# A change to a kernel

A Trainium2 kernel in raw Bass. Each change is traced through the code before it is run; then its result is given, and at the end why.

## The inputs

From the reference program:

~~~python
D_MODEL = 2048
BATCH = 1
SEQ = 256
DEPTH = 2
CHUNK = 64
EPS = 1e-6
N_BRANCH = 3
BRANCH_WIDTH = D_MODEL // 2
S5_WIDTH = BRANCH_WIDTH
S5_GROUP = 16
S5_GROUPS = S5_WIDTH // S5_GROUP
S5_STATE = 64
S5_BLOCK = 128
SSD_INNER = BRANCH_WIDTH
SSD_HEAD_DIM = 64
SSD_HEADS = SSD_INNER // SSD_HEAD_DIM
SSD_GROUPS = 2
SSD_STATE = 128
SSD_CONV = 4
SSD_CONV_DIM = SSD_INNER + 2 * SSD_GROUPS * SSD_STATE
ATT_HEAD_DIM = 64
ATT_HEADS = BRANCH_WIDTH // ATT_HEAD_DIM
ATT_KV_HEADS = 4
ATT_REP = ATT_HEADS // ATT_KV_HEADS
ATT_WIDTH = ATT_HEADS * ATT_HEAD_DIM
ATT_KV_WIDTH = ATT_KV_HEADS * ATT_HEAD_DIM
WINDOW = 128
WINDOW_CHUNKS = WINDOW // CHUNK
ROT_DIM = ATT_HEAD_DIM // 4
ROPE_THETA = 500000.0
IN_SIZES = (S5_WIDTH, S5_WIDTH, SSD_INNER, SSD_CONV_DIM, SSD_HEADS,
            ATT_WIDTH, ATT_KV_WIDTH, ATT_KV_WIDTH, ATT_WIDTH, N_BRANCH * D_MODEL)
D_IN = sum(IN_SIZES)
kernel_name = "hybrid_s5_ssd_swa_gated_trunk"
~~~

The reference program's inputs, by name, type and shape:

~~~text
x: float32 [1, 256, 2048]
norm_w: float32 [2, 2048]
w_in: float32 [2, 2048, 13328]
s5_a_re: float32 [2, 64, 64]
s5_a_im: float32 [2, 64, 64]
s5_b_re: float32 [2, 64, 64, 16]
s5_b_im: float32 [2, 64, 64, 16]
s5_c_re: float32 [2, 64, 16, 64]
s5_c_im: float32 [2, 64, 16, 64]
s5_d: float32 [2, 1024]
s5_log_dt: float32 [2, 64]
s5_w_glu: float32 [2, 1024, 1024]
s5_b_glu: float32 [2, 1024]
ssd_conv_w: float32 [2, 4, 1536]
ssd_conv_b: float32 [2, 1536]
ssd_dt_bias: float32 [2, 16]
ssd_a_log: float32 [2, 16]
ssd_d: float32 [2, 16]
ssd_norm_w: float32 [2, 1024]
att_q_norm: float32 [2, 64]
att_k_norm: float32 [2, 64]
att_sinks: float32 [2, 16]
w_branch: float32 [2, 3, 1024, 2048]
w_out: float32 [2, 2048, 2048]
~~~

## The kernel

This version passes the check below. Parts that the changes do not touch are left out, as marked.

~~~python
import math
from contextlib import ExitStack
import numpy as np
import concourse.bass as bass
from concourse import mybir
F32 = mybir.dt.float32
F32R = mybir.dt.float32r
ALU = mybir.AluOpType
ACT = mybir.ActivationFunctionType
AX = mybir.AxisListType
P = 128
D_MODEL, TOK, DEPTH = 2048, 256, 2
# ... lines 13 to 31 left out
U, SG, Z, XS, Q, AG, BC = 0, 8, 16, 24, 32, 40, 48
# ... lines 33 to 35 left out
for _n, _w in (("a_re", ST), ("a_im", ST), ("log_dt", ST), ("s5_d", BT), ("b_glu", BT), ("conv", 12 * 5),
               ("ssd_norm", BT), ("ssd_d", BT), ("q_norm", 1), ("k_norm", 1), ("dt_bias", 16), ("a_log", 16),
# ... lines 38 to 43 left out
for _n, _w in (("tri", TOK), ("strict", P), ("ident", P), ("ones", P), ("blk", P), ("rot", P), ("amask", 384),
               ("cos", TOK), ("sin", TOK), ("iota", TOK), ("bmask", 8), ("pick", 16), ("half_pi", 1), ("eps", 1)):
# ... lines 46 to 55 left out
def constants():
# ... lines 57 to 65 left out
    put("blk", (k[:, None] // HD) == (k[None, :] // HD))
    rot = np.zeros((P, P))
    half = HD // 8
    for h in (0, HD):
        for i in range(half):
            rot[h + half + i, h + i] = -1.0
            rot[h + i, h + half + i] = 1.0
    put("rot", rot)
# ... lines 74 to 82 left out
    cos, sin = np.ones((P, TOK)), np.zeros((P, TOK))
    for h in (0, HD):
        for i in range(half):
            for r in (h + i, h + half + i):
                cos[r], sin[r] = np.cos(ang[:, i]), np.sin(ang[:, i])
    put("cos", cos)
    put("sin", sin)
# ... lines 90 to 98 left out
    def mark(self, ins, name):
        self.seen.append(name)
        ins.then_inc(self.sem, 1)
        return ins
# ... lines 103 to 107 left out
def program(nc, x, norm_w, params, consts, bdense, stream, xs_out, order):
    with ExitStack() as ctx:
        def sem(name):
            return ctx.enter_context(nc.semaphore(name))
# ... lines 112 to 115 left out
        def sb(name, shape, dt=F32):
            n = 4
            for d in shape[1:]:
                n *= d
            o = top[0]
            top[0] += (n + 31) // 32 * 32
            return at(name, shape, dt, o)
# ... lines 123 to 125 left out
        w_hi = sb("w_hi", [P, RAW, PAIR], F32R)
        h_both = sb("h_both", [P, KT, 2, TOK], F32R)
        h_lo, h_hi = h_both[:, :, 0, :], h_both[:, :, 1, :]
        o_proj = top[0]
        proj = sb("proj", [P, NSLOT, TOK])
        ys = at("ys", [P, NSLOT, TOK], F32R, o_proj)
        cst = sb("cst", [P, NCC])
        par = sb("par", [P, NPP])
        nw = sb("nw", [P, DEPTH + 1, KT])
        kt = sb("kt", [P, 2, TOK])
        vt = sb("vt", [P, 2, TOK])
        rstd = sb("rstd", [P, TOK])
        ssum = sb("ssum", [P, TOK])
        rtok = sb("rtok", [P, 2])
        rhalf = sb("rhalf", [P, 2])
        gm = sb("gm", [P, 2, 384])
        s5p = sb("s5p", [P, 4, ST])
        pw = sb("pw", [P, LAG + 1, 2, ST])
        turn_hi = sb("turn_hi", [P, ST], F32R)
# ... lines 145 to 150 stand in the diff
        prod2 = at("prod2", [P, 2, TOK], F32, o_proj + (SG + 4) * TOK * 4)
        state = at("state", [P, 2, 4, CH], F32, o_proj + (SG + 6) * TOK * 4)
        xc = sb("xc", [P, TOK])
        o_tt = top[0]
        tt = sb("tt", [P, TOK])
        xdt = at("xdt", [P, 2, 2, 64], F32, o_tt)
        ex = sb("ex", [P, 2, 384])
        crow = sb("crow", [P, 2, TOK])
        pr = sb("pr", [P, 2, 384])
        pt = sb("pt", [P, 2, 384])
        qn = sb("qn", [P, TOK])
        qh = sb("qh", [P, TOK])
        rq = sb("rq", [P, TOK])
        rv = sb("rv", [P, TOK])
        tq = rq
        tz = sb("tz", [P, TOK])
        kcur = sb("kcur", [P, TOK])
        vcur = sb("vcur", [P, 2, 64])
        gt = sb("gt", [P, 2, WIDE])
# ... lines 170 to 221 left out
        b7 = ctx.enter_context(nc.psum_tensor("b7", [P, 512], F32))
# ... lines 223 to 270 left out
                s = Steps(sem({"P": "pe", "V": "vec", "A": "act", "G": "pool"}[e] + {"L": "_layer", "M": "_mix", "S": "_s5"}[kind]),
                          None if order is None else order[kind + e])
                steps[kind + e] = s
        LP, LV, LA, LG = (steps["L" + e] for e in "PVAG")
        MP, MV, MA, MG = (steps["M" + e] for e in "PVAG")
        SP, SV, SA, SGp = (steps["S" + e] for e in "PVAG")
        def C(name, w=None):
            a, n = CC[name]
            return cst[:, a:a + (w or n)]
        def PR(name, a=0, n=1):
            o = PP[name][0] + a
            return par[:, o:o + n]
        class Where:
# ... lines 284 to 288 left out
            def tile(self, L, I, c):
                for s in (MP, MV, MA, MG):
# ... lines 291 to 294 left out
            def last_tile(self, L):
                for s in (MP, MV, MA, MG, SP, SV, SA, SGp):
                    self.b[s] = self.e.snap((L * 8 + 9) * s.n)
            def wait(self, s, name, back=0):
                self.e.wait_ge(s.sem, self.b[s] + (s.place(name) - back * s.n))
# ... lines 300 to 303 left out
        def _(e):
# ... lines 305 to 318 left out
            with e.Fori(0, DEPTH) as L:
                def s5_in(I, more, weights=True, values=True):
# ... lines 321 to 325 left out
                    for g in range(2):
                        for l in range(LAG):
                            rows = slice(64 * g + 16 * l, 64 * g + 16 * l + 16)
                            if weights:
                                e.dma_start(lam[rows], lscr[LAG - 1 - l, :, g, bass.ds(i * 4, 4), :].rearrange("r j n -> r (j n)").unsqueeze(0)
# ... lines 331 to 414 left out
        def _(e):
# ... lines 416 to 431 left out
            def s5_tile(L, I, more, between):
# ... lines 433 to 435 left out
                SGp.mark(e.tensor_copy(cur5[:, 0:12].rearrange("p (a b) -> p a b", a=3),
                                       s5p[:, 1:4, bass.ds(I * 4 + more * 4, 4)]), "cur")
# ... lines 438 to 443 left out
                chunk = C("iota", CH).unsqueeze(1).broadcast_to([P, 4, CH])
                W.wait(SGp, "cur")
                SGp.mark(e.tensor_tensor(four(tA[:]), chunk, times(cur5[:, 0:4]), ALU.mult), "ta")
                W.wait(SA, "cos", 1)
# ... lines 448 to 463 left out
                c2 = par[:, at_c:at_c + 2 * ST * 16].rearrange("p (r s) -> p r s", r=2)[:, :, bass.ds(i * 64, 64)]
# ... lines 465 to 470 left out
                def power(r):
                    return pw[:, 1:LAG + 1, r, bass.ds(I * 4 + more * 4, 4)].rearrange("p t j -> p j t").unsqueeze(3).broadcast_to([P, 4, LAG, 16])
# ... lines 473 to 497 left out
                SGp.mark(e.tensor_copy(cur5[:, 16:17], par[:, bass.ds(i + PP["s5_d"][0], 1)]), "d")
                between()
                W.wait(SP, "C", 1)
# ... lines 501 to 511 left out
            with e.Fori(0, DEPTH) as L:
# ... lines 513 to 532 left out
                with e.Fori(0, 4) as I:
                    def parameters(c):
# ... lines 535 to 537 left out
                        W.wait(MA, "end", 2)
# ... lines 539 to 542 left out
                        MG.mark(e.tensor_copy(cc[:, 20:24].rearrange("p (b d) -> p b d", b=2), dta[:, 1, :, bass.ds(i * 2, 2)]), "cur1")
                        MG.mark(e.tensor_copy(cc[:, 5:11].rearrange("p (b d) -> p b d", b=3), csb[:, :, bass.ds(i * 2, 2)]), "cur3")
                        MG.mark(e.tensor_copy(cc[:, 24:26], par[:, bass.ds(i * 2 + PP["sinks"][0], 2)]), "cur2a")
                        MG.mark(e.tensor_copy(cc[:, 27:28], par[:, bass.ds(i + PP["ssd_d"][0], 1)]), "cur4a")
                        MG.mark(e.tensor_copy(cc[:, 0:5], par[:, bass.ds(i * 5 + PP["conv"][0], 5)]), "cur5")
# ... lines 548 to 554 left out
                        e.dma_start(crow[:], cscr[bass.ds(i * 2, 2), :].unsqueeze(0).broadcast_to([P, 2, TOK])).then_inc(cs_in, 16)
                    def values(c):
                        cc = cur[:, c, :]
                        W.tile(L, I, c)
                        if c == 0:
                            W.wait(MP, "A3", 1)
# ... lines 561 to 566 left out
                            MG.mark(e.tensor_copy(vcur[:], vt[:, :, bass.ds(I * 64, 64)]), "vcur")
# ... lines 568 to 594 left out
                with e.Fori(0, 4) as I:
                    for j in range(4):
# ... lines 597 to 599 left out
                        e.tensor_tensor(ssum[:], ssum[:], proj[:, bass.ds(I * 4 + (16 + j), 1), :].rearrange("p a b -> p (a b)"),
                                        ALU.add).then_inc(x_sum, 1)
        @block.scalar
        def _(e):
            W = Where(e)
            for s in (LA, MA, SA):
# ... lines 606 to 648 left out
            with e.Fori(0, DEPTH) as L:
                W.layer(L)
                nb = start(L, 0)
                for n in range(16):
                    hi(nb, n + LEAD)
                    if n == 0:
                        inv_sqrt(LA, "rs", rstd[:], sv[:, 1, :], sv[:, 0, :], lambda: W.wait(LV, "rs_v"))
                        e.wait_ge(par_in, e.snap((L + 1) * 16))
                        LA.mark(e.activation(sp[:, 0, :], PR("log_dt", 0, ST), ACT.Exp), "s5_dt")
                        LA.mark(e.activation(sd[:, 6, 0:16], PR("a_log", 0, 16), ACT.Exp), "exp_a")
                        LA.mark(e.activation(bgh[:], PR("b_glu", 0, BT), ACT.Copy, scale=0.5), "bgh")
                        W.wait(LV, "s5_ax")
                        LA.mark(e.activation(sp[:, 2, :], sp[:, 1, :], ACT.Tanh, scale=0.5), "s5_tanh")
                    if n == 1:
                        W.wait(LV, "turn_abs")
                        LA.mark(e.activation(sp[:, 5, :], sp[:, 3, :], ACT.Sin, scale=TWO_PI / 2), "s5_sin")
                        LA.mark(e.activation(sp[:, 6, :], sp[:, 4, :], ACT.Sin, scale=-TWO_PI / 2, bias=C("half_pi")), "s5_cos")
# ... lines 666 to 668 left out
                    if n == 15:
                        W.wait(LP, "cs")
                        LA.mark(e.activation(csr[0:16, :], b7[0:16, 0:TOK], ACT.Copy), "cs_row")
                        LA.mark(e.activation(csb[:, 0:2, :], b7[:, TOK:TOK + 32].rearrange("p (a b) -> p a b", a=2), ACT.Copy, scale=-1.0), "cs_own")
                        LA.mark(e.activation(csb[:, 2, :], b7[:, TOK + 32:TOK + 48], ACT.Copy), "cs_rest")
# ... lines 674 to 688 left out
                    if n == 15:
                        W.wait(LV, "k_fin")
                        e.dma_start(kscr.rearrange("a p t -> p a t"), kt[:]).then_inc(k_out, 16)
                        LA.mark(e.activation(small[:, 12:13], C("half_pi"), ACT.Copy), "prep_end")
                def sines():
                    W.wait(SGp, "frac")
                    W.wait(SV, "q2", 1)
                    SA.mark(e.activation(tab[:, 1, :], tB[:], ACT.Sin, scale=TWO_PI), "sin")
                    SA.mark(e.activation(tab[:, 0, :], tB[:], ACT.Abs), "abs")
                    W.wait(SA, "abs")
                    SA.mark(e.activation(tab[:, 0, :], tab[:, 0, :], ACT.Sin, scale=-TWO_PI, bias=C("half_pi")), "cos")
# ... lines 700 to 719 left out
                with e.Fori(0, 4) as I:
# ... lines 721 to 731 left out
                    for c in range(2):
# ... lines 733 to 735 left out
                        def decay_exp():
                            W.wait(MV, "dd1")
                            MA.mark(e.activation(ex[:], ex[:], ACT.Exp), "ex")
                        def att_exp():
                            W.wait(MV, "es")
                            for h in range(2):
                                for b, (lo_c, hi_c) in enumerate(((0, 128), (128, 384))):
                                    q = 2 * b + h
                                    MA.mark(e.activation(pr[:, h, lo_c:hi_c], pr[:, h, lo_c:hi_c], ACT.Exp, bias=small[:, 4 + q:5 + q],
                                                         accum_out=small[:, 16 + q:17 + q]), f"pe{b}{h}")
                            MA.mark(e.activation(small[:, 20:24], small[:, 20:24], ACT.Exp), "pes")
                        def att_norm():
                            W.wait(MV, "rden")
                            for h in range(2):
                                for b, (lo_c, hi_c) in enumerate(((0, 128), (128, 384))):
                                    q = 28 + 2 * b + h
                                    MA.mark(e.activation(pr[:, h, lo_c:hi_c], pr[:, h, lo_c:hi_c], ACT.Copy, scale=small[:, q:q + 1]), f"pn{b}{h}")
                        def pt_out(h):
                            W.wait(MP, "A2")
                            MA.mark(e.activation(pt[:, h], (b5, b6)[h][:, 0:384], ACT.Copy), f"pt{h}")
                        for t in range(6):
                            s = 6 * c + t
                            if t == 0:
                                W.wait(MV, "qh", 1)
                                MA.mark(e.activation(tq[:], proj[:, bass.ds(i + Q, 1), :], ACT.Square), "q_sq")
                            if t == 4:
                                att_exp()
                                att_norm()
                            if s % QUAD == QUAD - 1:
                                gate(s // QUAD, 0)
                            if t == 1:
                                inv_sqrt(MA, "q", qh[:], rq[:], rv[:], lambda: W.wait(MV, "q_v"))
                            if t == 5:
                                pt_out(0)
                                pt_out(1)
                            if s % QUAD == QUAD - 1:
                                gate(s // QUAD, 1)
                            if t == 1:
                                decay_exp()
                            hi(nb, s + LEAD)
                            if t == 0:
                                W.wait(MV, "conv3")
                                W.wait(MP, "ys", 1)
# ... lines 779 to 790 stand in the diff
                                W.settle()
                                MA.mark(e.activation(ys[:, bass.ds(i + AG, 1), :], proj[:, bass.ds(i + Q, 1), :], ACT.Copy), "end")
                W.last_tile(L)
                W.wait(SV, "s5g2")
                W.wait(MV, "end")
                W.wait(MP, "A3")
                W.wait(SGp, "end")
                W.wait(MG, "end")
                for tok in range(2):
                    e.wait_ge(spilled[tok], e.snap((L + 1) * N_GROUP * 16 + 16))
                nb = start(L, N_SG)
                def sg_tanh(j):
                    if j >= 2:
                        W.wait(LV, f"sg_b{j - 2}")
                    W.wait(LV, "sg_out")
                    LA.mark(e.activation(tsg[:, j % 2], proj[:, SG + 2 * j:SG + 2 * j + 2, :], ACT.Tanh, scale=0.5), f"sg_t{j}")
                def ssd_hi(q):
                    W.wait(LV, f"ssd_w{q}")
# ... lines 809 to 860 left out
                with e.Fori(0, 3) as I:
                    nb = start(L, N_OUT, I, 4)
                    for j in range(4):
# ... lines 864 to 866 left out
                        e.activation(proj[:, bass.ds(I * 4 + (16 + j), 1), :], proj[:, bass.ds(I * 4 + j, 1), :], ACT.Square).then_inc(x_sq, 1)
                    e.dma_start(xs_out[L + 1][:, bass.ds(I * 4, 4), :], proj[:, bass.ds(I * 4, 4), :]).then_inc(x_out, 16)
# ... lines 869 to 886 left out
        def _(e):
# ... lines 888 to 895 left out
            def tt_(out, a, b, op):
                return e.tensor_tensor(out, a, b, op)
# ... lines 898 to 909 left out
            S_A = {LV: LA, MV: MA}
# ... lines 911 to 940 left out
            with e.Fori(0, DEPTH) as L:
                W.layer(L)
                count = [0]
                def chain(ins, name=None):
                    name = name or f"c{count[0]}"
                    count[0] += 1
                    LV.mark(ins, name)
                    W.wait(LV, name)
                def S(k):
                    return sp[:, k, :]
                a_re, a_im = PR("a_re", 0, ST), PR("a_im", 0, ST)
# ... lines 952 to 1009 left out
                c_re = PR("c_re", 0, ST * 16).rearrange("p (j h) -> p j h", h=16)
                c_im = PR("c_im", 0, ST * 16).rearrange("p (j h) -> p j h", h=16)
# ... lines 1012 to 1060 left out
                for n in range(16):
# ... lines 1062 to 1102 left out
                    if n == 6:
                        W.wait(LP, "dt")
                        for t in range(2):
                            LV.mark(tt_(sd[:, 0, t * 16:t * 16 + 16], b6[:, 256 + t * 16:272 + t * 16], PR("dt_bias", 0, 16), ALU.add),
# ... lines 1107 to 1113 left out
                    if 4 <= n < 8:
                        t = n - 4
                        W.wait(LV, f"in{t}")
                        if t >= 2:
                            W.wait(LV, f"bc_silu{t - 2}")
                        conv(bc_dst(t), proj[:, BC + t, :], lambda k, t=t: PR("conv", (8 + t) * 5 + k), LV, f"bc_conv{t}_")
                    if n == 12:
                        dt_softplus()
                    if n == 9:
                        W.wait(LP, "k_ss")
                        LV.mark(e.tensor_scalar(kk[:, 3, :], b7[:], 1.0 / HD, EPS, ALU.mult, ALU.add), "k_v")
                    if n == 10:
                        newton(LV, "k", kk[:, 0, :], kk[:, 1, :], kk[:, 3, :])
                        chain(e.scalar_tensor_tensor(kk[:, 1, :], ktf, PR("k_norm"), kk[:, 0, :], ALU.mult, ALU.mult), "kn")
                    if n == 13:
                        for g in range(2):
                            W.wait(LP, f"G{g}")
                            b = (b4, b5)[g]
                            tri = C("tri", P)
# ... lines 1133 to 1138 stand in the diff
                        chain(tt_(two(kk[:, 3, :]), two(b6[:]), twice(C("sin")), ALU.mult))
                        chain(tt_(ktf, kk[:, 0, :], kk[:, 3, :], ALU.add), "k_fin")
                        chain(e.tensor_scalar(small[:, 9:10], C("half_pi"), 0.0, None, ALU.mult), "prep_end")
                e.wait_ge(in_read, e.snap(L * 34 + 2))
                W.settle()
                def s5_halves(I, more):
                    v = b4[:].rearrange("p (a b) -> p a b", a=2)
                    w2, st2 = prod2[:], state[:].rearrange("p r j c -> p r (j c)")
                    def table(k):
                        return tab[:, k, :].unsqueeze(1).broadcast_to([P, 2, TOK])
                    def taps():
                        W.wait(SP, "KV")
                        W.wait(SP, "C", 1)
                        SV.mark(tt_(kb[:].rearrange("p t (g h) -> p t g h", g=8),
                                    bs[:, 256:256 + LAG * 16].rearrange("p (t h) -> p t h", t=LAG).unsqueeze(2).broadcast_to([P, LAG, 8, 16]),
                                    C("bmask").unsqueeze(1).unsqueeze(3).broadcast_to([P, LAG, 8, 16]), ALU.mult), "kb")
                    def back():
                        W.wait(SA, "cos")
                        W.wait(SV, "sim", 1)
# ... lines 1158 to 1169 left out
                    def forth():
                        W.wait(SV, "wim")
                        W.wait(SP, "C", 1)
# ... lines 1173 to 1178 left out
                    u = flat(proj[:, bass.ds(I + (U + more), 1), :])
                    def out():
                        W.wait(SP, "C")
                        W.wait(SGp, "d")
                        SV.mark(e.scalar_tensor_tensor(y5[:], u, cur5[:, 16:17], ps_s5, ALU.mult, ALU.add), "y5")
                    def gelu_inner():
                        W.wait(SA, "y5sq")
                        SV.mark(e.tensor_scalar(t5[:], t5[:], 0.044715, 1.0, ALU.mult, ALU.add), "g5a")
                        W.wait(SV, "g5a")
                        SV.mark(tt_(t5[:], t5[:], y5[:], ALU.mult), "g5b")
                    def gelu():
                        W.wait(SA, "g5t")
                        SV.mark(e.scalar_tensor_tensor(u.rearrange("p (c l) -> p l c", l=LAG), t5[:].rearrange("p (l c) -> p l c", l=LAG), 1.0,
                                                       y5[:].rearrange("p (l c) -> p l c", l=LAG), ALU.add, ALU.mult), "s5g2")
                    return taps, back, inputs, scan, forth, states, out, gelu_inner, gelu
                with e.Fori(0, 4) as I:
# ... lines 1195 to 1197 left out
                    taps, back, inputs, scan, forth, states, out, gelu_inner, gelu = s5_halves(I, 0)
                    for s in range(8):
                        to = flat(proj[:, bass.ds(I * 8 + (16 + s), 1), :])
# ... lines 1201 to 1214 left out
                        if s == 6:
                            gelu_inner()
                        if s == 7:
                            gelu()
                e.wait_ge(lo_done, e.snap(L * N_LAYER + N_GATE + LEAD + RAW))
                W.settle()
                with e.Fori(0, 4) as I:
# ... lines 1222 to 1224 left out
                    taps, back, inputs, scan, forth, states, out, gelu_inner, gelu = s5_halves(I, 4)
                    for c in range(2):
# ... lines 1227 to 1229 left out
                        def slot(k):
                            return flat(proj[:, bass.ds(i + k, 1), :])
                        def decays():
                            e.wait_ge(cs_in, turn_in + 16 * c)
                            W.wait(MG, "cur3")
                            W.wait(MP, "ys", 1)
# ... lines 1236 to 1240 left out
                        def st_make():
                            W.wait(MA, "ex")
                            MV.mark(tt_(ex[:], ex[:], gm[:, bass.ds(I // 2, 1), :].broadcast_to([P, 2, 384]), ALU.mult), "ST")
                        def att_scores():
                            W.wait(MP, "A1")
                            for h in range(2):
                                MV.mark(e.scalar_tensor_tensor(pr[:, h], (b7, b6)[h][:, 0:384], HD ** -0.5, C("amask"), ALU.mult, ALU.add), f"sc{h}")
                            W.wait(MV, "sc1")
# ... lines 1249 to 1255 left out
                            MV.mark(e.scalar_tensor_tensor(by_head(4), by_head(0), -1.0, nsink, ALU.mult, ALU.min), "nm")
                            W.wait(MV, "nm")
                            MV.mark(tt_(by_head(20), by_head(4), nsink, ALU.subtract), "es")
                        def att_sum():
                            W.wait(MA, "pes")
                            MV.mark(tt_(small[:, 24:28], small[:, 20:24], small[:, 16:20], ALU.add), "den")
                            W.wait(MV, "den")
                            W.wait(MA, "pn11", 1)
                            MV.mark(e.reciprocal(small[:, 28:32], small[:, 24:28]), "rden")
                        for t in range(6):
                            s = 6 * c + t
                            if t == 0:
                                W.wait(MG, "cur5")
                                W.wait(MP, "xT", 1)
                                W.wait(MV, "yz", 1)
                                conv(xc[:], slot(XS), lambda k: cc[:, k:1 + k], MV, "conv")
                                lo(nb, s + LEAD)
                                W.wait(MA, "xc_tanh")
                                MV.mark(e.scalar_tensor_tensor(xc[:], tt[:], 1.0, xc[:], ALU.add, ALU.mult), "xc")
                                decays()
                            if t == 1:
                                W.wait(MP, "q_ss")
                                MV.mark(e.tensor_scalar(rv[:], b7[:, 0:256], 1.0 / HD, EPS, ALU.mult, ALU.add), "q_v")
                                W.wait(MP, "xT")
                                W.wait(MV, "xc")
                                W.wait(MG, "cur1")
# ... lines 1282 to 1317 stand in the diff
                                W.wait(MA, "tz")
                                MV.mark(e.scalar_tensor_tensor(tz[:], tz[:], 1.0, slot(Z), ALU.add, ALU.mult), "zb")
                                W.wait(MA, "ta")
                                MV.mark(e.scalar_tensor_tensor(ta[:], ta[:], 1.0, slot(AG), ALU.add, ALU.mult), "ab")
# ... lines 1322 to 1334 stand in the diff
                W.last_tile(L)
                W.wait(MP, "A3")
                W.wait(SGp, "end")
                W.wait(MG, "end")
                nb = e.snap(L * N_LAYER + N_SG)
                nj = e.snap(L * N_JOIN + 32)
                def ssd_lo(q):
                    W.wait(LA, f"ssd_hi{q}")
                    LV.mark(tt_(ys[:, Z + 2 * q:Z + 2 * q + 2, :], proj[:, Z + 2 * q:Z + 2 * q + 2, :],
                                ys[:, XS + 2 * q:XS + 2 * q + 2, :].bitcast(F32), ALU.subtract), f"ssd_lo{q}")
                def glu_lo(j):
                    W.wait(LA, f"glu_hi{j}")
                    LV.mark(tt_(ys[:, 2 * j:2 * j + 2, :], proj[:, 2 * j:2 * j + 2, :],
                                ys[:, SG + 2 * j:SG + 2 * j + 2, :].bitcast(F32), ALU.subtract), f"glu_lo{j}")
                for n in range(12):
                    if n < 8:
                        join(proj[:, SG + n, :], n, nj + (n + 1), half=t5)
                        LV.mark(tt_(proj[:, SG + n, :], proj[:, SG + n, :], rstd[:], ALU.mult), "sg_out" if n == 7 else f"sg{n}")
# ... lines 1353 to 1373 left out
                    if n in (6, 7):
                        for m in range(4 * n - 24, 4 * n - 20):
                            LV.mark(e.scalar_tensor_tensor(proj[:, Z + m, :], proj[:, Z + m, :], PR("ssd_norm", m), acc[:, 0, 0:TOK],
# ... lines 1377 to 1389 left out
                def branch(n, tok):
                    B, slot = n // 3, n % 3
# ... lines 1392 to 1396 left out
                    if slot == 0 and B:
                        W.wait(LP, f"turn{B - 1}1")
                    if slot == 2:
                        W.wait(LV, f"br_a{n - 1}{tok}")
                    LV.mark(e.scalar_tensor_tensor((tmp if slot else acc)[:, tok, :], gin[:, n % 2, tok, :], 1.0, mm[:, tok, :],
                                                   ALU.add, ALU.mult), f"br_p{n}{tok}")
                    if slot:
# ... lines 1404 to 1423 left out
                with e.Fori(0, 3) as I:
                    nb = e.snap(L * N_LAYER + N_OUT + I * 4)
                    e.wait_ge(x_back, e.snap((L + 1) * 16))
                    for j in range(4):
                        e.wait_ge(pair_done, nb + (j + 3))
                        x_tile = flat(proj[:, bass.ds(I * 4 + j, 1), :])
                        tt_(x_tile, mm[:, j % 2, 0:256], flat(x_old[:, bass.ds(I * 4 + j, 1), :]), ALU.add).then_inc(x_part, 1)
# ... lines 1431 to 1435 left out
                        e.tensor_scalar(flat(proj[:, bass.ds(I * 4 + j + 32, 1), :]), x_tile,
                                        flat(nw[:, bass.ds(L + 1, 1), bass.ds(I * 4 + j, 1)]), None, ALU.mult).then_inc(x_w, 1)
# ... lines 1438 to 1440 left out
                for j in range(4):
# ... lines 1442 to 1452 left out
                    e.tensor_scalar(proj[:, 44 + j, :], proj[:, 12 + j, :], flat(nw[:, bass.ds(L + 1, 1), 12 + j:13 + j]), None,
# ... lines 1454 to 1461 left out
        def _(e):
            W = Where(e)
            for s in (LP, MP, SP):
# ... lines 1465 to 1513 left out
            with e.Fori(0, DEPTH) as L:
# ... lines 1515 to 1520 left out
                for n in range(16):
# ... lines 1522 to 1538 left out
                    if n == 1:
                        e.wait_ge(const_in, 16)
                        e.wait_ge(x_sum, xs)
                        LP.mark(e.matmul(b4[:, 0:TOK], C("ones"), ssum[:], start=True, stop=True), "ss")
                    if n == 3:
                        W.wait(LV, "rs_n4")
                        for t in range(2):
                            ins = e.matmul(b5[:, t:t + 1], rstd[:, t * P:t * P + P], C("ident", 1), start=True, stop=True)
                        LP.mark(ins, "rtok")
                    if n == 4:
                        e.wait_ge(par_in, e.snap((L + 1) * 16))
                        W.settle()
                        for k4 in range(0, KT, 4):
                            for side in (h_lo, h_hi):
                                for g in range(4):
                                    k = k4 + g
                                    ins = e.matmul(b6[32 * g:32 * g + 16, 0:256], PR("w_dt", 16 * k, 16), side[:, k, :].bitcast(F32),
                                                   start=k4 == 0 and side is h_lo, stop=k4 == KT - 4 and side is h_hi)
                        LP.mark(ins, "dt_t")
                    if n == 6:
                        W.wait(LV, "dt_s")
                        W.settle()
                        for t in range(2):
                            ins = e.matmul(b6[:, 256 + t * 16:272 + t * 16], sv[:, 0, t * P:t * P + P], C("pick"), start=True, stop=True)
                        LP.mark(ins, "dt")
                    if n == 5:
                        W.wait(LV, "powers")
                        W.wait(LV, "rtok")
                        for h in range(2):
                            ins = e.transpose(b5[:, h * P:h * P + P], pw[:, 2 * h:2 * h + 2].rearrange("p t r s -> p (t r s)"), C("ident"))
                        LP.mark(ins, "lam_T")
                    if n == 8:
                        W.wait(LA, "k_sq")
                        LP.mark(e.matmul(b7[:], C("blk"), kk[:, 0, :], start=True, stop=True), "k_ss")
                    if n == 15:
                        W.wait(LV, "dta")
                        W.wait(LV, "k_v")
                        for b in range(2):
                            e.matmul(b7[0:16, b * P:b * P + P], dta[:, 0, b, :], C("tri", P), start=True, stop=True)
                        e.matmul(b7[:, TOK:TOK + 32], C("tri", P), dta[:, 0].rearrange("p a b -> p (a b)"), start=True, stop=True)
                        LP.mark(e.matmul(b7[:, TOK + 32:TOK + 48], C("strict"), dta[:, 0, 0, :], start=True, stop=True), "cs")
# ... lines 1580 to 1586 left out
                    if n == 13:
                        W.wait(LV, "kn")
                        LP.mark(e.matmul(b6[:], C("rot"), kk[:, 1, :], start=True, stop=True), "k_rot")
                def s5_products(I, more):
                    i = I + more
                    own = bd[:, 2 * TOK:3 * TOK].rearrange("p (r j h) -> p r j h", r=2, j=4)
                    def kv():
                        e.wait_ge(s5_w, e.snap((L * 8 + i + 1) * 144))
                        e.wait_ge(s5_u, e.snap((L * 8 + i + 1) * 128))
                        W.wait(SGp, "bw3")
                        W.wait(SGp, "cl2")
                        W.wait(SV, "p2", 1)
                        W.wait(SV, "kb", 1)
                        for r in range(2):
                            for j in range(4):
                                e.matmul(bs[32 * j:32 * j + 32, 256:256 + LAG * 16], own[:, r, j, :],
                                         cl[:, r, j, 0:LAG, :].rearrange("p t h -> p (t h)"), start=r == 0, stop=r == 1)
                        for r in range(2):
                            for j in range(4):
                                for g in range(2):
                                    rows = slice(64 * g, 64 * g + 64)
                                    ins = e.matmul(b4[rows, r * 256 + j * CH:r * 256 + j * CH + CH], bw[rows, r, j * 64:j * 64 + 64],
                                                   ut[rows, j, :], start=True, stop=True)
                        SP.mark(ins, "KV")
                    def cs():
                        u = proj[:, bass.ds(i + U, 1), :].rearrange("p a b -> p (a b)")
                        W.wait(SV, "kb")
                        W.wait(SV, "y5", 1)
                        for t in range(LAG):
                            e.matmul(ps_s5[:, t * CH:TOK], kb[:, t, :], u[:, 0:TOK - t * CH], start=t == 0, stop=False)
                        W.wait(SGp, "cz1")
                        W.wait(SV, "sim")
                        for l in range(LAG):
                            for r in range(2):
                                for j in range(4):
                                    ins = e.matmul(ps_s5[32 * j:32 * j + 32, l * CH + 1:l * CH + CH], cz[:, r, j, l, :], state[:, r, j, 0:CH - 1],
                                                   start=False, stop=l == LAG - 1 and r == 1)
                        SP.mark(ins, "C")
                    return kv, cs
                W.settle()
                with e.Fori(0, 4) as I:
                    nb = e.snap(L * N_LAYER + N_IN + I * 8)
                    W.s5(L, I, 0)
                    kv, cs = s5_products(I, 0)
                    rb = e.snap(L * 34 + I * 8)
                    for s in range(8):
                        e.wait_ge(in_read, rb + (s + 1))
                        pair(nb, s)
                        if s == 1:
# ... lines 1636 to 1641 stand in the diff
                    W.s5(L, I, 4)
                    keys = e.snap((L * 4 + I + 1) * 32)
                    freed = e.snap((L * N_GROUP + I * 3) * 2)
                    in_done = e.snap(L * 34 + 33)
                    kv, cs = s5_products(I, 4)
                    for c in range(2):
                        W.tile(L, I, c)
                        i = I * 2 + c
                        def ssd_y():
                            W.wait(MV, "ST")
                            for h in range(2):
                                e.matmul(ps_ssd[64 * h:64 * h + 64, :], xdt[:, 0, h, :], ex[:, h, 0:256], start=True, stop=False)
                            for h in range(2):
                                ins = e.matmul(ps_ssd[64 * h:64 * h + 64, 128:256], xdt[:, 1, h, :], ex[:, h, 256:384], start=False, stop=True)
                            MP.mark(ins, "ys")
                        def a1():
                            W.wait(MV, "qh")
                            if c == 0:
                                W.wait(MG, "vcur")
                                e.wait_ge(k_in, keys)
                            for lo_c, hi_c, q in ((0, 128, 0), (128, 384, 1)):
                                for h in range(2):
                                    rows = slice(64 * h, 64 * h + 64)
                                    ins = e.matmul((b7, b6)[h][:, lo_c:hi_c], qh[rows, q * P:q * P + P], kcur[rows, 0:hi_c - lo_c], start=True, stop=True)
                            MP.mark(ins, "A1")
                        def a2():
                            W.wait(MA, "pn11")
                            for h in range(2):
                                for q in range(3):
                                    ins = e.transpose((b5, b6)[h][:, q * P:q * P + P], pr[:, h, q * P:q * P + P], C("ident"))
                            MP.mark(ins, "A2")
                        def a3():
                            W.wait(MA, "pt1")
                            W.wait(MV, "yv")
                            for h in range(2):
                                e.matmul(ps_att[64 * h:64 * h + 64, :], vcur[:, 0, :], pt[:, h, 0:256], start=True, stop=False)
                            for h in range(2):
                                ins = e.matmul(ps_att[64 * h:64 * h + 64, 128:256], vcur[:, 1, :], pt[:, h, 256:384], start=False, stop=True)
# ... lines 1680 to 1693 stand in the diff
                        for t in range(6):
                            s = 6 * c + t
                            q = s % QUAD
                            def free(tok):
                                if s == 0:
                                    e.wait_ge(in_read, in_done + tok)
                                e.wait_ge(gated, freed + (s // QUAD * 2 + tok + 1))
# ... lines 1701 to 1720 stand in the diff
                    if n < 8:
                        if n < 2:
                            e.wait_ge(gated, e.snap((L + 1) * N_GROUP * 2 + (n + 1)))
                        else:
                            W.wait(LV, f"sg{n - 2}")
                        pair(nb, n)
                    else:
                        if n == 8:
                            W.wait(LV, "g2_lo")
                        if n < 10:
                            W.wait(LV, ("sg6", "sg_out")[n - 8])
                        else:
                            W.wait(LA, f"glu_t{2 * n - 19}")
                        units(nb, n, [(g2_hi, g2_lo)] * 2)
                    if n == 5:
                        W.wait(LG, "ssd_add3")
                        for a in range(2):
                            ins = e.matmul(b4[:, 0:256], C("ones"), ssq[:, 0, a * 256:a * 256 + 256], start=a == 0, stop=a == 1)
                        LP.mark(ins, "ssd_ss3")
                sides = [(ys[:, SG:SG + BT, :], ys[:, U:U + BT, :]), (ys[:, XS:XS + BT, :], ys[:, Z:Z + BT, :]),
                         (ys[:, AG:AG + BT, :], ys[:, Q:Q + BT, :])]
# ... lines 1742 to 1744 left out
                def turn(B):
                    W.wait(LV, f"br_a{3 * B + 2}1")
                    for half in range(2):
                        for m in range(2):
                            for tok in range(2):
                                at_d = (2 * half + m) * P
                                ins = e.transpose((b4, b5)[half][:, m * TOK + tok * P:m * TOK + tok * P + P],
                                                  acc[:, tok, at_d:at_d + P], C("ident"))
# ... lines 1753 to 1801 left out
def lay_out(i):
# ... lines 1803 to 1816 left out
    par = {
# ... lines 1818 to 1824 left out
        "q_norm": np.tile(i["att_q_norm"], (1, 2))[:, :, None], "k_norm": np.tile(i["att_k_norm"], (1, 2))[:, :, None],
# ... lines 1826 to 1856 left out
    for B in range(D_MODEL // WIDE):
        for slot, br in enumerate(BRANCHES):
            for q in range(KT // QUAD):
                wide(N_GATE + (3 * B + slot) * QUAD + q, w_in, QUAD * q, at["gates"] + br * D_MODEL + B * WIDE)
# ... lines 1861 to 1863 left out
    for B in range(D_MODEL // WIDE):
        for slot, br in enumerate(BRANCHES):
            for half in range(2):
                wide(N_BR + (3 * B + slot) * 2 + half, i["w_branch"][:, br].reshape(DEPTH, BT, P, D_MODEL), QUAD * half, B * WIDE)
# ... lines 1868 to 1891 left out
~~~

## The check

Each version is built for the chip and then run in the instruction-level simulator with its race detector on. The run must end, and the outputs must be finite and agree with the reference within bounds. A version can fail by a data race, a semaphore race, a deadlock, NaN or inf, wrong values, a read of memory that it has not written, or a refusal by the build. The simulator fills memory that was never written with NaN and refuses most reads of bytes that still belong to an earlier tile.

## Change 1, to the kernel above

~~~diff
--- before.py
+++ after.py
@@ -145,6 +145,7 @@
         dta = sb("dta", [P, 2, 2, 16])
         bgh = sb("bgh", [P, BT])
         csb = sb("csb", [P, 3, 16])
+        rotw = sb("rotw", [P, P])
         work = top[0]
         tab = at("tab", [P, 2, TOK], F32, o_proj + SG * TOK * 4)
         prod = at("prod", [P, 2, TOK], F32, o_proj + (SG + 2) * TOK * 4)
@@ -779,12 +780,12 @@
                                 MA.mark(e.activation(tt[:], xc[:], ACT.Tanh, scale=0.5), "xc_tanh")
                             if s == 2:
                                 sines()
-                            if s == 9:
+                            if s == 10:
                                 gelu_square()
                             if t == 4:
                                 MA.mark(e.activation(tz[:], proj[:, bass.ds(i + Z, 1), :], ACT.Tanh, scale=0.5), "tz")
                                 MA.mark(e.activation(ta[:], proj[:, bass.ds(i + AG, 1), :], ACT.Tanh, scale=0.5), "ta")
-                            if s == 10:
+                            if s == 11:
                                 gelu_tanh()
                             if t == 5:
                                 W.wait(MV, "yatt")
@@ -1133,6 +1134,8 @@
                             LV.mark(e.scalar_tensor_tensor(gm[:, g, 0:128], b[:, 0:128], 0.25, tri, ALU.mult, ALU.mult), f"gm{g}0")
                             LV.mark(e.tensor_scalar(gm[:, g, 128:256], b[:, 128:256], 0.25, None, ALU.mult), f"gm{g}1")
                             LV.mark(e.scalar_tensor_tensor(gm[:, g, 256:384], b[:, 256:384], 0.25, tri, ALU.mult, ALU.mult), f"gm{g}2")
+                    if n == 11:
+                        chain(e.tensor_scalar(rotw[:], C("rot"), PR("q_norm"), None, ALU.mult), "rotw")
                     if n == 14:
                         LV.mark(tt_(two(kk[:, 0, :]), two(kk[:, 1, :]), twice(C("cos")), ALU.mult), "k_c")
                         W.wait(LP, "k_rot")
@@ -1282,36 +1285,36 @@
                                 MV.mark(tt_(xdt[:], b6[:, 0:256].rearrange("p (a h d) -> p a h d", a=2, h=2),
                                             cc[:, 20:24].rearrange("p (a h) -> p a h", a=2).unsqueeze(3).broadcast_to([P, 2, 2, 64]),
                                             ALU.mult), "xdt")
+                                W.wait(MV, "qh", 1)
+                                MV.mark(e.scalar_tensor_tensor(qn[:], slot(Q), PR("q_norm"), C("cos"), ALU.mult, ALU.mult), "q_c")
+                                W.wait(MP, "q_rot")
+                                MV.mark(tt_(tz[:], b7[:, 256:512], C("sin"), ALU.mult), "q_s")
+                                W.wait(MV, "q_s")
+                                MV.mark(tt_(qn[:], qn[:], tz[:], ALU.add), "qn")
                                 if c:
                                     forth()
                                     states()
                                 newton(MV, "q", qh[:], rq[:], rv[:])
-                                W.wait(MP, "q_rot", 1)
-                                MV.mark(e.scalar_tensor_tensor(qn[:], slot(Q), PR("q_norm"), qh[:], ALU.mult, ALU.mult), "qn")
+                                W.wait(MV, "qn")
+                                MV.mark(tt_(qh[:], qn[:], qh[:], ALU.mult), "qh")
+                                st_make()
                                 lo(nb, s + LEAD)
                             if t == 2:
-                                W.wait(MV, "qn")
-                                MV.mark(tt_(qh[:], qn[:], C("cos"), ALU.mult), "q_c")
-                                st_make()
-                                W.wait(MP, "q_rot")
-                                MV.mark(tt_(rq[:], b7[:, 256:512], C("sin"), ALU.mult), "q_s")
-                                W.wait(MV, "q_s")
-                                MV.mark(tt_(qh[:], qh[:], rq[:], ALU.add), "qh")
                                 lo(nb, s + LEAD)
-                                if c:
-                                    out()
                             if t == 3:
                                 att_scores()
                                 lo(nb, s + LEAD)
                                 if c:
-                                    gelu_inner()
+                                    out()
                             if t == 4:
                                 att_sum()
                                 W.wait(MP, "ys")
                                 W.wait(MG, "cur4")
                                 MV.mark(e.scalar_tensor_tensor(xc[:], xc[:], cc[:, 27:28], ps_ssd, ALU.mult, ALU.add), "yv")
                                 lo(nb, s + LEAD)
-                                if not c:
+                                if c:
+                                    gelu_inner()
+                                else:
                                     taps()
                                     back()
                             if t == 5:
@@ -1322,13 +1325,13 @@
                                 if not c:
                                     inputs()
                                     scan()
-                                else:
-                                    gelu()
                                 W.wait(MP, "A3")
                                 W.wait(MV, "ab")
                                 MV.mark(e.scalar_tensor_tensor(slot(Q), ps_att, 0.5, ta[:], ALU.mult, ALU.mult), "yatt")
                                 MV.mark(e.scalar_tensor_tensor(slot(Z), xc[:], 0.5, tz[:], ALU.mult, ALU.mult), "yz")
                                 lo(nb, s + LEAD)
+                                if c:
+                                    gelu()
                                 W.wait(MA, "end")
                                 MV.mark(tt_(flat(ys[:, bass.ds(i + Q, 1), :]), slot(Q),
                                             flat(ys[:, bass.ds(i + AG, 1), :]).bitcast(F32), ALU.subtract), "end")
@@ -1636,6 +1639,7 @@
                             kv()
                         if s == 5:
                             cs()
+                W.wait(LV, "rotw")
                 W.settle()
                 with e.Fori(0, 4) as I:
                     nb = e.snap(L * N_LAYER + N_GATE + I * 12)
@@ -1680,14 +1684,13 @@
                             MP.mark(ins, "A3")
                         def halfway(t):
                             def stage(q):
-                                if q == 2 and t == 1:
-                                    W.wait(MA, "q_sq")
-                                    W.wait(MV, "q_s", 1)
-                                    W.wait(MV, "sc1", 1)
-                                    MP.mark(e.matmul(b7[:, 0:256], C("blk"), tq[:], start=True, stop=True), "q_ss")
                                 if q == 2 and t == 3:
-                                    W.wait(MV, "qn")
-                                    MP.mark(e.matmul(b7[:, 256:512], C("rot"), qn[:], start=True, stop=True), "q_rot")
+                                    a1()
+                                    ssd_y()
+                                    if c == 0:
+                                        kv()
+                                    else:
+                                        cs()
                                 if q == 3 and t == 5:
                                     a2()
                             return stage
@@ -1701,20 +1704,18 @@
                             block(nb, s, lambda k: (h_hi[:, QUAD * q + k, :], h_lo[:, QUAD * q + k, :]), q == 0, q == QUAD - 1,
                                   free, gate_sum, halfway(t))
                             if t == 1:
+                                W.wait(MA, "q_sq")
+                                W.wait(MV, "sc1", 1)
+                                MP.mark(e.matmul(b7[:, 0:256], C("blk"), tq[:], start=True, stop=True), "q_ss")
+                                MP.mark(e.matmul(b7[:, 256:512], rotw[:], proj[:, bass.ds(i + Q, 1), :].rearrange("p a b -> p (a b)"),
+                                                 start=True, stop=True), "q_rot")
                                 W.wait(MV, "xc")
                                 W.wait(MA, "pt1", 1)
                                 for a in range(2):
                                     ins = e.transpose(b6[:, a * P:a * P + P], xc[:, a * P:a * P + P], C("ident"))
                                 MP.mark(ins, "xT")
-                            if t == 3:
-                                a1()
-                                ssd_y()
                             if t == 5:
                                 a3()
-                            if s == 3:
-                                kv()
-                            if s == 8:
-                                cs()
                 W.last_tile(L)
                 nb = e.snap(L * N_LAYER + N_SG)
                 for n in range(12):
~~~

### Trace

1. Hunks in order.
 - Allocation: `rotw`, [P, P] F32, 512 bytes per partition, placed before `work = top[0]`.
 - Scalar queue: `gelu_square` moves from s 9 to 10, `gelu_tanh` from 10 to 11.
 - Vector, n == 11: `rotw = rot * q_norm`, per-partition scalar, mark "rotw" on LV.
 - Vector, t == 1: new "q_c", "q_s" and "qn" over `qn`, `tz` and b7[:, 256:512]; "qh" becomes `qn * qh`; `st_make` moves up from t 2. `out` goes from s 8 to 9, `gelu_inner` from 9 to 10, `gelu` to after `lo` at s 11.
 - Tensor: one `W.wait(LV, "rotw")` per layer. "q_ss" and "q_rot" move behind block t == 1. `a1`, `ssd_y`, `kv` and `cs` move inside block t == 3.

2. Algebra. A matmul gives `lhsT.T @ rhs`. The old form is rot.T @ (q·w·r), with w per partition and r the inverse norm. `rotw[k, m] = rot[k, m]·w[k]`, so rotw.T @ q = rot.T @ (w·q). The scalar `PR("q_norm")` is [P, 1] and runs over partition k, which is the contraction index, so it is on the right side. r comes from `blk`, which sums over 64 partitions of one head; `rot` only mixes partitions inside one head, so r commutes with it. qh = (q·w·cos + rot(w·q)·sin)·r equals the old value. Closed.

3. Operands of "rotw". `C("rot")` is in `cst`, `PR("q_norm")` in `par`; both are SBUF fp32. The write is [P,128] on the Vector engine. Earlier reads of `par` on this queue in the same layer (`PR("a_re")`, and `PR("dt_bias")` at n 6) come before n 11, so the parameters have landed. In layer 1 the write overwrites `rotw`, last read by "q_rot" of layer 0; the vector queue has waited `MP "A3"` after the last tile, which follows that read on the tensor queue. The `chain` waits on its own mark. The reader waits `W.wait(LV, "rotw")`. The name is fixed, and the `c{count}` numbering of other chains is untouched, except that `chain` is given a name and the count still rises; the numbers differ but are given by replay from `order`. No fault.

4. "rotw" is read by the tensor engine in plain F32, with `proj[:, bass.ds(i + Q, 1), :]` rearranged to [P, 256] F32. Both operands are F32, like `u` in `cs`. The output b7[:, 256:512] is 256 columns in one bank. Legal.

5. PSUM bank b7 is the shared one. "q_ss" and "q_rot" are two tensor writes to disjoint halves, both `start=True, stop=True`; the clear by the second touches bits only, and q_ss is finished as a group. The vector reads b7[:, 0:256] for "q_v" after `W.wait(MP, "q_ss")`. Question: can the vector read b7 for "q_v" while the tensor engine still writes "q_rot" to b7? On the vector side, t == 1 begins with
 `W.wait(MP, "q_ss")` then `MV.mark(e.tensor_scalar(rv[:], b7[:, 0:256], ...), "q_v")`.
 On the tensor side "q_rot" is issued directly behind "q_ss" with no wait on "q_v". When "q_ss" completes, its increment frees the vector read of b7, while the q_rot matmul streams 256 fp32 columns into the same bank.

6. Test against the marks. `W.wait(MP, "q_ss")` waits for `b + place("q_ss")`, a count on the MP semaphore. "q_rot" is the next mark, so its place is one higher. The wait passes at q_ss. Nothing between the mark and the read waits for "q_rot"; `W.wait(MP, "xT")` stands after "q_v". So "q_v" and "q_rot" are unordered on all 128 partitions of bank b7. The Trainium skill's PSUM page says a TensorE write and a VectorE read on one bank and quadrant at once raise `PSUM_COLLISION`, disjoint columns included, and that the hardware does not arbitrate.

7. Was this separated before? Formerly "q_rot" stood in `halfway` at t == 3 behind `W.wait(MV, "qn")`, and "qn" follows "q_v" on the vector queue through the newton steps. So the old code held q_rot until q_v was done; the removed wait `W.wait(MV, "qn")` carried that order. `W.wait(MA, "q_sq")` and `W.wait(MV, "sc1", 1)` look at earlier marks: the latter is of the previous tile. Neither orders q_v of this tile. The suspicion stands, as a bank conflict.

8. Timing of the overlap. The tensor queue is in order, and q_rot starts as soon as q_ss streams out. The vector engine sits at `W.wait(MP, "q_ss")` if it is ahead. Its t == 0 work (conv, `xc`, `decays`) precedes; the tensor engine meanwhile runs a block with `free` waits. On a tile where the vector engine is late, the read falls after q_rot, and no simultaneous access takes place; an order-based detector still finds no edge. On a tile where the vector engine waits, the overlap is real.

9. Data in b7[:, 256:512]. "q_s" waits "q_rot" and reads it. The next write there is `a1`, with (128, 384) into b7, after `W.wait(MV, "qh")`, which follows q_s. The previous tile's scores in b7[:, 0:384] are read before "sc1", and the new q_rot stands behind `W.wait(MV, "sc1", 1)`. sc0 reads b7 and precedes sc1. The previous q_s is before that. Closed.

10. `proj` slot Q is read by q_rot; the writer "yatt" of this tile waits "A3", later on the tensor queue. Closed. `tz` is written by "q_s" at t 1; its previous reader is "yz" on the same queue, behind which t 0 waits `W.wait(MV, "yz", 1)`. The scalar write of `tz` for this tile, at t == 4, must come after "qn" has read `tz`. On the scalar queue, `att_exp` at t 4 waits `MV "es"`, which follows `A1`, "qh" and "qn". Closed.

11. `qn`: "q_c" writes behind `W.wait(MV, "qh", 1)`, and the previous "qh" was the last reader. "qn" waits "q_s", which lies behind "q_c". Scalar writes qh at "q" inv_sqrt after its own wait on "qh" one tile back at t 0; a1 of the previous tile, reading qh, precedes "A1", and "sc0" waits for it; the scalar queue waited "es" of that tile. Closed.

12. `st_make` waits `MA "ex"`, and `decay_exp` runs on the scalar queue at t 1 behind inv_sqrt, which waits "q_v". `hi(nb, s + LEAD)` comes after it. No cycle.

13. Tensor block t == 3 calls `a1` at q == 2; it waits "qh", needing xT of t 1, issued already. `ssd_y` waits "ST". `kv` at s 3 and `cs` at s 9 match `out` at s 9, `gelu_square` at 10, `gelu_inner` at 10, `gelu_tanh` and `gelu` at 11. On the vector queue at s 9, `att_scores` waits "A1", then `lo`, then `out` waits "C". `block` and its operand waits are left out. At s 11 "gelu" comes after `lo` and before "end"; the scalar `gelu_tanh` precedes its "end" work. No cycle seen. `kv` and `cs` use b4 and the S5 banks; the `stage` hook lies inside an open accumulation of `block`, whose banks are not printed, but `a1` in b6 and b7 and `a2` in b5 and b6 show the hook already used for those.

14. Weighing: the algebra, the new buffer and the slot lifetimes hold. The first fault met is in the first tile of layer 0: "q_v" reads b7 while nothing holds back "q_rot" from writing the same bank. It is missing on every schedule as an order, and the overlap is likely when the vector engine is waiting at "q_ss". A detector that tracked only bytes would see disjoint columns, which leaves some chance of passing. The forecast is a data race of the PSUM bank kind.

Verdict before the run: it fails with a data race (chance of passing: 30 in 100).

### Result

The version failed with a data race.

~~~text
PsumBankConflict: PSUM bank conflict (core 0): DVE READ(b7) and the earlier PE WRITE(b7) both use PSUM bank 7, partitions 0-31, and nothing orders them: the earlier instruction is PE instruction #2131 and engine DVE is only synchronized with PE instructions through #2130.
Prior Instruction I-7138 :  PE Matmult out=[dt.float32@b7_set+256:[[512, 128], [1, 256]]] in=[dt.float32@proj_53_set:R[PE_tmp_7136][[13312, 128], [1, 256]], dt.float32@rotw_71_set:[[128, 128], [1, 128]]] start_tensor_calc=True stop_tensor_calc=True tile_size=(128, 128) tile_position=(0, 0)  update:S[pe_mix]++1
Current Instruction I-4264 : DVE TensorScalarPtr wait:S[pe_mix]>=R[DVE_tmp_4261] out=[dt.float32@rv_86_set:[[256, 128], [1, 256]]] in=[dt.float32@b7_set:[[512, 128], [1, 256]], 0.015625, 0.000001] op0=AluOpType.mult reverse0=False op1=AluOpType.add reverse1=False apply_transpose=False is_tensor_scalar_addr=False is_scalar_tensor_tensor=False is_tensor_tensor_scan=False negate_second_output=False  update:S[vec_mix]++1
~~~

## Trying a fix

Steps 5 to 7 found it: PE #2131 is the new "q_rot" writing `b7[:, 256:512]`; the DVE read is "q_v", whose `pe_mix` wait reaches only #2130, "q_ss". Waiting for the later mark orders both writes before "q_v" and leaves the two matmuls adjacent.

~~~diff
--- before.py
+++ after.py
@@ -1278,5 +1278,5 @@
                                 decays()
                             if t == 1:
-                                W.wait(MP, "q_ss")
+                                W.wait(MP, "q_rot")
                                 MV.mark(e.tensor_scalar(rv[:], b7[:, 0:256], 1.0 / HD, EPS, ALU.mult, ALU.add), "q_v")
                                 W.wait(MP, "xT")
~~~

"q_rot" follows "q_ss" on one queue, so its count covers both and "q_v" reads a quiet bank. "q_rot" needs no vector result of this tile, so no cycle arises, and no mark is added. The next write to b7, in `a1`, waits for "qh", behind both reads. The remaining risk is a second fault in the moved S5 steps or in left-out bank assignments; passing is likelier than not. Chance of passing: 72 in 100.

The patched version passed the check.

The run confirms that one longer wait is enough for the check; the patched version was not run on a chip. It cures the fault: "q_v" now starts behind both matmuls. It keeps the change. The second `W.wait(MP, "q_rot")`, before "q_s", stays and is redundant. Passing does not prove each moved hunk by itself.

## Why change 1 failed

The deciding rule is in the Trainium skill's PSUM page: order is needed per bank and 32-partition quadrant, and disjoint columns do not help. Before the change, `W.wait(MV, "qn")` held "q_rot" until "q_v" had read the bank.

A chip would be harmed when the accesses overlap: the same page gives `PSUM_COLLISION` and wrong data for colliding reads.

The trace in hindsight. The forecast was right; steps 5 to 7 decided it. Step 13 is false where it says "`a1` in b6 and b7 and `a2` in b5 and b6 show the hook already used for those". Before the change `stage` held only "q_ss" and "q_rot" in b7 and `a2` in b5 and b6; `a1` stood after the block. Step 3, on mark replay, and step 13, on `block`, rest on left-out lines. Step 14's "first tile of layer 0" is not shown by the message. The message settles step 14's doubt about a detector tracking only bytes: it reports by bank. The patched version keeps the moved `a1`, `ssd_y`, `kv` and `cs`, and passes.

To carry over. When a matmul is moved, check that every Vector or Scalar access to the same PSUM bank and 32-partition quadrant is ordered with it, before it or after it; a wait for an earlier matmul on the queue does not cover it, and disjoint columns give no protection.
